# A change to a kernel

A Trainium2 kernel in raw Bass for eight cores. Each change is traced through the code before it is run; then its result is given, and at the end why.

## The inputs

From the reference program:

~~~python
D_MODEL = 1024
BATCH = 8
SEQ = 2048
DEPTH = 4
N_META = 16
EXPAND = 2
D_INNER = EXPAND * D_MODEL
POOL_WINDOWS = (2, 4, 8, 16)
N_POOL_GROUPS = len(POOL_WINDOWS)
POOL_GROUP = D_INNER // N_POOL_GROUPS
GLA_HEADS = 4
GLA_DK_TOTAL = D_INNER // 2
GLA_DK = GLA_DK_TOTAL // GLA_HEADS
GLA_DV = D_INNER // GLA_HEADS
GATE_RANK = 16
GATE_TAU = 16.0
CHUNK = 64
EPS = 1e-6
N_POOL_LAYERS = (DEPTH + 1) // 2
N_GLA_LAYERS = DEPTH // 2
GLA_IN = 2 * GLA_DK_TOTAL + 2 * D_INNER + GATE_RANK
kernel_name = "hybrid_pool_gla_meta_trunk"
def setup_inputs(seed: int = 0) -> dict:
    key = jax.random.key(seed)
    ks = jax.random.split(key, 16)
    f32 = jnp.float32
    nrm = lambda k, shape, s: jax.random.normal(k, shape, f32) * s
    return {
        "x": nrm(ks[0], (BATCH, SEQ, D_MODEL), 1.0),
        "meta": nrm(ks[1], (N_META, D_MODEL), 1.0),
        "final_norm": 1.0 + nrm(ks[2], (D_MODEL,), 0.02),
        "pool_norm": 1.0 + nrm(ks[3], (N_POOL_LAYERS, D_MODEL), 0.02),
        "pool_w_in": nrm(ks[4], (N_POOL_LAYERS, D_MODEL, 2 * D_INNER), D_MODEL ** -0.5),
        "pool_w_grp": nrm(ks[5], (N_POOL_LAYERS, N_POOL_GROUPS, POOL_GROUP, POOL_GROUP), POOL_GROUP ** -0.5),
        "pool_scale": 1.0 + nrm(ks[6], (N_POOL_LAYERS, D_INNER), 0.02),
        "pool_w_out": nrm(ks[7], (N_POOL_LAYERS, D_INNER, D_MODEL), D_INNER ** -0.5),
        "gla_norm": 1.0 + nrm(ks[8], (N_GLA_LAYERS, D_MODEL), 0.02),
        "gla_w_in": nrm(ks[9], (N_GLA_LAYERS, D_MODEL, GLA_IN), D_MODEL ** -0.5),
        "gla_w_gate2": nrm(ks[10], (N_GLA_LAYERS, GATE_RANK, GLA_DK_TOTAL), GATE_RANK ** -0.5),
        "gla_b_gate": nrm(ks[11], (N_GLA_LAYERS, GLA_DK_TOTAL), 0.1),
        "gla_head_norm": 1.0 + nrm(ks[12], (N_GLA_LAYERS, D_INNER), 0.02),
        "gla_w_out": nrm(ks[13], (N_GLA_LAYERS, D_INNER, D_MODEL), D_INNER ** -0.5),
    }
~~~

## The kernel

This version passes the check below. Parts that the changes do not touch are left out, as marked.

~~~python
from contextlib import ExitStack
import heapq
import numpy as np
import concourse.bass as bass
import concourse.mybir as mybir
from concourse.bass_utils import run_bass_kernel_spmd
F32 = mybir.dt.float32
BF16 = mybir.dt.bfloat16
AF = mybir.ActivationFunctionType
ALU = mybir.AluOpType
D = 1024
SEQ = 2048
NMETA = 16
L = SEQ + NMETA
NT = 17
DI = 2048
WINS = (2, 4, 8, 16)
EPS = 1e-6
ENGS = ("pe", "act", "dve", "pool", "sp")
class Buf:
    __slots__ = ("name", "lw", "rd", "psum", "lo", "hi", "phase", "over")
    def __init__(self, name, psum=False, lo=None, hi=None, phase=None):
        self.name = name
        self.lw = None
        self.rd = []
        self.psum = psum
        self.lo, self.hi, self.phase = lo, hi, phase
        self.over = []
class Op:
    __slots__ = ("i", "eng", "fn", "deps", "dur", "tail", "sem", "bytes", "idx", "semval", "done", "prio", "users", "nd", "vc", "start", "lat", "port", "boost")
class Prog:
    SEM = 120.0
    PE_SLACK = 200.0
    DMA_NS_PER_BYTE = 1.0 / 270.0
    DMA_FIX = 2200.0
    def __init__(self):
        self.ops = []
        self.dsems = {}
        self.boost = 0.0
    def _touch(self, op, reads, writes):
        deps = {}
        def need(o, raw):
            if o is None or o is op:
                return
            deps[o.i] = deps.get(o.i, False) or raw
# ... lines 46 to 69 left out
    def _new(self, eng, fn, reads, writes, dur, tail):
        op = Op()
        op.i = len(self.ops)
        op.eng, op.fn, op.dur, op.tail = eng, fn, dur, tail
        op.sem, op.bytes, op.lat, op.port, op.boost = None, 0, 0.0, False, self.boost
        op.prio = (op.i, op.i)
        self.ops.append(op)
        self._touch(op, reads, writes)
        return op
    def op(self, eng, fn, reads, writes, dur, tail=150.0, port=False):
        o = self._new(eng, fn, reads, writes, dur, tail)
        o.port = port
        return o
    def dma(self, queue, sem, fn, reads, writes, nbytes, lat=0.0):
        op = self._new(queue, fn, reads, writes, 570.0 if queue == "pool" else 60.0, 0.0)
        op.lat = lat
        op.sem, op.bytes = sem, nbytes
        self.dsems.setdefault(sem, 0)
        return op
# ... lines 89 to 103 left out
        def release(o):
            t = 0.0
            for d in o.deps:
                do = ops[d]
                lat = self.SEM + (self.PE_SLACK if o.eng == "pe" else 0.0)
                if do.eng == o.eng and do.sem is None:
                    lat = 0.0
                t = max(t, do.done + lat)
            heapq.heappush(future[o.eng], (t, o.prio, o.i))
# ... lines 113 to 232 left out
    def emit(self, nc, E):
        esem = {e: E(nc.semaphore("s_" + e)) for e in ENGS}
        dsem = {s: E(nc.semaphore("d_" + s)) for s in self.dsems}
        block = E(nc.Block())
        def replay(e, h):
            for waits, o in self.q[e]:
                for k, v in waits.items():
                    h.wait_ge(esem[k] if k in esem else dsem[k], v)
                ins = o.fn(h)
                if ins is None:
                    continue
                if o.sem is not None:
                    ins.then_inc(dsem[o.sem], 16)
                else:
                    ins.then_inc(esem[e], 1)
        @block.tensor
        def _(h):
            replay("pe", h)
        @block.scalar
        def _(h):
            replay("act", h)
        @block.vector
        def _(h):
            replay("dve", h)
        @block.gpsimd
        def _(h):
            replay("pool", h)
        @block.sync
        def _(h):
            replay("sp", h)
def host_consts():
    c = np.zeros((128, 512), np.float32)
    c[:, 320:336] = np.tile(np.concatenate([np.triu(np.ones((16, 16), np.float32)), np.zeros((16, 16), np.float32)]), (4, 1))
    c[:, 0:128] = c[:, 128:256] = np.triu(np.ones((128, 128), np.float32))
    inv = np.ones((4, 16), np.float32)
    for g, w in enumerate(WINS):
        for t in range(16):
            inv[g, t] = float(w) / min(t + 1, w)
    c[:, 256:320] = inv.reshape(1, 64)
    return c
BLOCKS = [([0, 1], 0, 144)] + [([2 * k, 2 * k + 1], 144 + 256 * (k - 1), 256) for k in range(1, 8)] + [([16], 1936, 128)]
NB = len(BLOCKS)
BOOST = 8000.0
LAZY = 4
LZ = (1,)
FT = NB - 2
FB = NB - 2
GROUPS = (1, 3, 2, 0)
LAG = {2: 2, 4: 2, 8: 4, 16: 4}
def tile_col0(i):
    return 0 if i == 0 else NMETA + (i - 1) * 128
def free_n(ap):
    n = 1
    for s in ap.shape[1:]:
        n *= s
    return n
def build(n_layers=4):
    nc = bass.Bass("TRN2", target_bir_lowering=False, dynamic_dma_scratch_size=4096)
    dt = lambda name, shape: nc.dram_tensor(name, shape, F32, kind="ExternalInput").ap()
# ... lines 292 to 298 left out
    out = nc.dram_tensor("out", [128, 8 * SEQ], F32, kind="ExternalOutput").ap()
    P = Prog()
    es = ExitStack()
    E = es.enter_context
    sb = lambda name, shape, dtype: E(nc.sbuf_tensor(name, shape, dtype))
    hS = sb("h", [128, 8 * L], F32)
    hB = [hS[:, 8 * c0:8 * (c0 + n)].rearrange("p (k n) -> p k n", k=8) for _, c0, n in BLOCKS]
    hnT = sb("hnT", [128, 8, L], BF16)
    Wt = [[sb("W%d%d" % (s, p), [128, 4096], BF16) for p in range(4)] for s in range(2)]
# ... lines 308 to 315 left out
    gT = sb("gT", [128, 40], F32)
    epsc = sb("epsc", [128, 1], F32)
    Wglr = sb("Wglr", [128, 8, 32], BF16)
    wg2 = sb("wg2", [128, 512], BF16)
# ... lines 320 to 323 left out
    PS = [E(nc.psum_tensor("ps%d" % i, [128, 512], F32)) for i in range(8)]
    bank = [Buf("bank%d" % i, psum=True) for i in range(8)]
    hb = [Buf("h%d" % i) for i in range(NB)]
    hnTb = [Buf("hnT%d" % i) for i in range(NT)]
    Wb = [[[Buf("W%d%d%d" % (s, p, q)) for q in range(4)] for p in range(4)] for s in range(2)]
    b_vec, b_gT = Buf("vec"), Buf("gT")
    b_glrT = [Buf("glrT%d" % i) for i in range(NB)]
    b_wglr, b_wg2 = Buf("wglr"), [Buf("wg2a"), Buf("wg2b")]
    b_sqA = Buf("sqA")
    b_sqh_, b_sql_ = [Buf("sqh0"), Buf("sqh1")], [Buf("sql0"), Buf("sql1")]
    plan = [
        ("Eq", 0, F32, [128, 2, 256]), ("Ek", 2048, F32, [128, 2, 256]),
        ("qe0", 4096, BF16, [128, 2, 256]), ("qe1", 5120, BF16, [128, 2, 256]),
        ("ke0", 6144, BF16, [128, 2, 256]), ("ke1", 7168, BF16, [128, 2, 256]),
        ("kd0", 8192, BF16, [128, 2, 2, 128]), ("kd1", 9216, BF16, [128, 2, 2, 128]),
        ("vb0", 10240, BF16, [128, 512]), ("vb1", 11264, BF16, [128, 512]), ("vb2", 12288, BF16, [128, 512]),
        ("el0", 13312, F32, [128, 2, 2]), ("el1", 13344, F32, [128, 2, 2]),
        ("el2", 13376, F32, [128, 2, 2]), ("el3", 13408, F32, [128, 2, 2]),
        ("U0", 13440, F32, [128, 4, 272]), ("S0", 13440, F32, [128, 512]), ("S1", 15488, F32, [128, 512]),
        ("SB", 17792, F32, [128, 4, 272]), ("la", 17792, F32, [128, 2, 256]), ("Sb00", 19840, BF16, [128, 512]), ("Sb01", 20864, BF16, [128, 512]),
        ("sg0", 22144, F32, [128, 2, 256]), ("gs0", 22144, F32, [128, 2, 256]),
        ("sg1", 24192, F32, [128, 2, 256]), ("gs1", 24192, F32, [128, 2, 256]),
        ("Y0", 26240, BF16, [128, 4, 256]), ("sz0", 26240, BF16, [128, 4, 256]),
        ("Y1", 28288, BF16, [128, 4, 256]), ("sz1", 28288, BF16, [128, 4, 256]),
        ("Y2", 30336, BF16, [128, 4, 256]), ("sz2", 30336, BF16, [128, 4, 256]),
        ("U1", 32384, F32, [128, 4, 272]), ("onesf", 0, F32, [128, 128]), ("sqT", 22144, F32, [128, 8, 128]), ("yt", 32384, F32, [128, 4, 256]),
        ("SA", 36736, F32, [128, 4, 272]), ("o2", 36736, BF16, [128, 4, 128]), ("o2s", 37760, F32, [128, 2, 128]),
        ("rs", 38784, F32, [128, 256]), ("os", 39808, BF16, [128, 256]), ("am0", 40320, BF16, [128, 256]),
        ("am1", 41088, BF16, [128, 256]), ("Sb10", 41600, BF16, [128, 512]), ("Sb11", 42624, BF16, [128, 512]),
    ]
    ARENA = 43648
    arena = sb("arena", [128, ARENA // 4], F32)
    base = nc.sbuf_base - ARENA
    A, T = {}, {}
    for name, lo, dtype, shape in plan:
        size = (2 if dtype == BF16 else 4) * int(np.prod(shape[1:]))
        T[name] = nc.alloc_sbuf_tensor_at(name, shape, dtype, offset=base + lo)
        b = Buf(name, lo=lo, hi=lo + size)
        for c in A.values():
            if b.lo < c.hi and c.lo < b.hi:
                b.over.append(c)
                c.over.append(b)
        A[name] = b
    def mm(reads, writes, lst, side=1):
        dur = 0.0
        for o_, l_, r_, st, sp_ in lst:
            dur += max(28.0, (free_n(r_) / 2.4 + 2.5) / side)
        def fn(e):
            ins = None
            for o_, l_, r_, st, sp_ in lst:
                ins = e.matmul(o_, lhsT=l_, rhs=r_, start=st, stop=sp_)
            return ins
        P.op("pe", fn, reads, writes, dur, 170.0)
    def act(reads, writes, out_, in_, func, scale=1.0, bias=0.0, psum=False):
        dur = free_n(in_) / 1.2 + (165.0 if psum else 200.0)
        for v in (scale, bias):
            if not isinstance(v, float):
                dur += 93.0
        kw = {}
        if not (isinstance(bias, float) and bias == 0.0):
            kw["bias"] = bias
        return P.op("act", lambda e: e.activation(out=out_, in_=in_, func=func, scale=scale, **kw), reads, writes, dur, 60.0)
    def dve_dur(n):
        return n / 0.96 + 150.0
    def stt(reads, writes, out_, a, s, b, op0, op1):
        P.op("dve", lambda e: e.scalar_tensor_tensor(out=out_, in0=a, scalar=s, in1=b, op0=op0, op1=op1),
             reads, writes, dve_dur(free_n(out_)) + (0.0 if isinstance(s, float) else 55.0), 40.0, not any(b_.psum for b_ in reads))
    def tt(eng, reads, writes, out_, a, b, op):
        n = free_n(out_)
        P.op(eng, lambda e: e.tensor_tensor(out=out_, in0=a, in1=b, op=op), reads, writes,
             dve_dur(n) if eng == "dve" else n * 1.95 + 180.0, 60.0, not any(b_.psum for b_ in reads))
    def copy(eng, reads, writes, out_, a):
        n = free_n(out_)
        P.op(eng, lambda e: e.tensor_copy(out=out_, in_=a), reads, writes,
             dve_dur(n) if eng == "dve" else n * 1.0 + 190.0, 60.0, eng == "pool")
    def dma(queue, sem, out_, in_, reads, writes, nbytes):
        P.dma(queue, sem, lambda q: q.dma_start(out=out_, in_=in_), reads, writes, nbytes)
    b_tri, b_iw, b_seg, b_kem, b_mtri = Buf("tri"), Buf("iw"), Buf("seg"), Buf("kem"), Buf("mtri")
    b_ones, b_eps, b_nb = Buf("ones"), Buf("eps"), Buf("nb")
    P.op("dve", lambda e: e.memset(ones[:], 1.0), [], [b_ones], 100.0)
    P.op("dve", lambda e: e.memset(epsc[:], EPS), [], [b_eps], 100.0)
    P.op("pool", lambda e: e.memset(kem[:], 0.0), [], [b_kem], 300.0)
    P.op("pool", lambda e: e.memset(seg[:], 1.0), [], [b_seg], 600.0)
    P.op("pool", lambda e: e.memset(seg[:, :].rearrange("p (s m) -> p s m", s=4)[:, :, 0:1], 0.0), [], [b_seg], 200.0)
    def warm(k):
        mm([b_ones], [bank[0]], [(PS[0][:, 0:128], ones[:], ones[:], True, True) for _ in range(k)])
    pscale = lambda j, c: vec[:, 16 * j + c:16 * j + c + 1]
    hnorm = lambda j, c: vec[:, 32 + 16 * j + c:32 + 16 * j + c + 1]
    def load_x(bi):
        tiles, c0, n = BLOCKS[bi]
        dma("pool", "x%d" % bi, hS[:, 8 * c0:8 * (c0 + n)], x[:, 8 * c0:8 * (c0 + n)], [], [hb[bi]], 128 * 8 * n * 4)
    units = [(li, u) for li in range(n_layers) for u in range(4)]
    def wload(ui, p, c0, c1, dst, name, bufs, after=None):
        op = P.dma("pool", name, lambda q: q.dma_start(out=dst, in_=wpack[ui][:, c0:c1]), [], bufs, 128 * (c1 - c0) * 4)
        if after is not None:
            op.deps[after.i] = True
        return op
    wg_at = {}
    pend = []
    def last_pe():
        return next(o for o in reversed(P.ops) if o.eng == "pe")
    def quarter(ui, p, c, q, dq=None):
        s = ui % 2
        d = q if dq is None else dq
        def go():
            wload(ui, p, c, c + 1024, Wt[s][p][:, 1024 * d:1024 * d + 1024], "W%d%d%d" % (s, p, d), [Wb[s][p][d]], last_pe())
        pend.append((ui, go))
    def pump(k):
        for _ in range(min(k, len(pend))):
            pend.pop(0)[1]()
    def load_unit(ui):
        if ui >= len(units):
            return
        li, u = units[ui]
        s = ui % 2
        W = Wt[s]
        if li % 2 == 0:
            if ui == 0:
                wg_at[ui] = (Wt[1][2][:, 2048:4096], Wb[1][2][2:4])
                load_x(0)
                load_x(1)
                wload(ui, 2, 0, 2048, wg_at[ui][0], "Wg", Wb[1][2][2:4])
                def piece(p, q):
                    wload(ui, p, 4096 * p + 2048 * q, 4096 * p + 2048 * q + 2048, W[p][:, 2048 * q:2048 * q + 2048],
                          "Wi%d%d" % (p, q), Wb[s][p][2 * q:2 * q + 2])
                piece(3, 0)
                piece(3, 1)
                load_x(2)
                piece(1, 0)
                piece(1, 1)
                load_x(3)
                wload(ui, 2, 8192, 12288, W[2][:], "Wi2", Wb[s][2])
                for i in range(4, NB):
                    load_x(i)
            else:
                wg_at[ui] = (W[2][:, 0:2048], Wb[s][2][0:2])
                for q in range(4):
                    quarter(ui, 3, 12288 + 1024 * q, q)
                for q in range(2):
                    quarter(ui, 2, 1024 * q, q)
                for q in range(4):
                    quarter(ui, 1, 4096 + 1024 * q, q)
        else:
            for p in range(4):
                for q in range(4):
                    quarter(ui, p, 4096 * p + 1024 * q, q)
    later = []
    def defer(k, fn):
        later.append([k, fn])
    def slot():
        due = []
        for it in later:
            it[0] -= 1
            if it[0] <= 0:
                due.append(it)
        for it in due:
            later.remove(it)
        for it in due:
            it[1]()
    rot = [0]
    projs = [(0, 1, 2, 3)]
    def proj_bank():
        b = projs[0][rot[0] % len(projs[0])]
        rot[0] += 1
        return b
    orot = [0]
    outs = [(4, 5, 6)]
    def out_bank():
        b = outs[0][orot[0] % len(outs[0])]
        orot[0] += 1
        return b
    statb = [7]
    def fold(ui, part):
        s = ui % 2
        W = Wt[s]
# ... lines 499 to 513 left out
    def fold_later(ui):
        if ui < len(units) and units[ui][0] % 2 == 0:
            for part in range(4):
                defer(part + 1, lambda part=part: fold(ui, part))
    def norm1(bi, eng="pool", after=None, direct=False):
        tiles, c0, n = BLOCKS[bi]
        hts = [hnTb[t_] for t_ in tiles]
# ... lines 521 to 540 left out
    def norm2(li, bi):
        tiles, c0, n = BLOCKS[bi]
        hts = [hnTb[t_] for t_ in tiles]
        k_ = bi % 2
# ... lines 545 to 565 left out
        else:
            a0 = max(c0, NMETA)
            o0 = a0 - c0
            for kc in range(8):
                stt([hb[bi], b_rb, b_gT], [halves[bi][kc // 4] if bi >= FT else hb[bi]], hB[bi][:, kc, o0:n], hB[bi][:, kc, o0:n], gT[:, 32 + kc:33 + kc], r[:, o0:n],
                    ALU.mult, ALU.mult)
                if bi >= FT and kc % 4 == 3:
                    dma("sp", "out%d%d" % (bi, kc // 4), out[:, 8 * (a0 - NMETA):8 * (c0 + n - NMETA)].rearrange("p (k n) -> p k n", k=8)[:, kc - 3:kc + 1, :],
                        hB[bi][:, kc - 3:kc + 1, o0:n], [halves[bi][kc // 4]], [], 128 * 4 * n * 4)
            ov = out[:, 8 * (a0 - NMETA):8 * (c0 + n - NMETA)].rearrange("p (k n) -> p k n", k=8)
            if bi < FT:
                dma("sp", "out%d" % (bi % 4), ov, hB[bi][:, :, o0:n], [hb[bi]], [], 128 * 8 * n * 4)
    def glr_block(bi):
        tiles, c0, n = BLOCKS[bi]
        b = proj_bank() if statb[0] is None else statb[0]
        mm([hnTb[t_] for t_ in tiles] + [b_wglr], [bank[b]],
           [(PS[b][32 * q:32 * q + 32, 0:n], Wglr[:, 2 * q + e_, :], hnT[:, 2 * q + e_, c0:c0 + n], e_ == 0, e_ == 1)
            for e_ in range(2) for q in range(4)], 2)
        act([bank[b]], [b_glrT[bi]], glrT[:, c0:c0 + n], PS[b][:, 0:n], AF.Copy, psum=True)
    def lazy(li, step, second):
        bi = LAZY + step - second
        if li - 1 not in LZ or not LAZY <= bi < NB:
            return
        if second:
            norm2(li, bi)
        else:
            norm1(bi)
    def after_block(li, bi):
        if li in LZ and bi >= LAZY:
            return
        norm1(bi, "pool", None, li == n_layers - 1 and bi >= FB)
        def rest():
            norm2(li + 1 if li + 1 < n_layers else 4, bi)
            if li + 1 < n_layers and (li + 1) % 2 == 1:
                defer(2, lambda: glr_block(bi))
        defer(3, rest)
    def gla_consts(j):
        dma("pool", "wglr", Wglr[:, :, :], wglrp[j].rearrange("p (kc n) -> p kc n", kc=8), [hb[NB - 1]], [b_wglr], 128 * 8 * 32 * 4)
        for hd in range(2):
            load_wg2(j, hd)
    def load_wg2(j, hd):
        k = hd % 2
        dma("pool", "wg2%d" % k, wg2[:, k * 256:(k + 1) * 256], wg2p[j][:, hd * 256:(hd + 1) * 256], [b_wglr], [b_wg2[k]], 128 * 1024)
    def resid(bi, Wo, wb, y, yb, lo):
        tiles, c0, n = BLOCKS[bi]
        w = n - lo
        for g in range(4):
            b = out_bank()
            po = PS[b][:, 0:2 * w].rearrange("p (f m) -> p f m", f=2)
            mm([yb] + wb, [bank[b]],
               [(po[:, f, :], Wo[:, kc, (2 * g + f) * 128:(2 * g + f + 1) * 128], y[:, kc, lo:n], kc == 0, kc == 3)
                for f in range(2) for kc in range(4)])
            hh = hB[bi][:, 2 * g:2 * g + 2, lo:n]
            tt("dve", [bank[b], hb[bi]], [hb[bi]], hh, hh, po, ALU.add)
    def pool_layer(li, ui0):
        j = li // 2
        projs[0] = (0, 1, 2, 3)
        outs[0] = (4, 5, 6)
        statb[0] = 7
        for gi in range(4):
            ui = ui0 + gi
            u = GROUPS[gi]
            w = WINS[u]
            s = ui % 2
            W = Wt[s]
            Wc = W[0][:, :].rearrange("p (kc n) -> p kc n", kc=8)
            Wz = W[1][:, :].rearrange("p (k kc n) -> p k kc n", k=2, kc=8)
            Wo = W[2][:, :].rearrange("p (oc n) -> p oc n", oc=4)
            def pool_block(bi, gi=gi, ui=ui, s=s, Wo=Wo, w=w, u=u, Wc=Wc, Wz=Wz):
                tiles, c0, n = BLOCKS[bi]
                rd = [hnTb[t_] for t_ in tiles]
                Un = "U%d" % ((gi * NB + bi) % 2)
                Uo = "U%d" % ((gi * NB + bi + 1) % 2)
                Yn = "Y%d" % ((gi * NB + bi) % 3)
                U, Up, Y = T[Un], T[Uo], T[Yn]
                def zproj(ks=(0, 1)):
                    for k in ks:
                        b = proj_bank()
                        pz = PS[b][:, 0:2 * n].rearrange("p (f m) -> p f m", f=2)
                        mm(rd + Wb[s][1][2 * k:2 * k + 2], [bank[b]],
                           [(pz[:, f, :], Wz[:, k, kc, f * 128:(f + 1) * 128], hnT[:, kc, c0:c0 + n], kc == 0, kc == 7)
                            for f in range(2) for kc in range(8)])
                        sg = T["sg%d" % k]
                        sgb = A["sg%d" % k]
                        act([bank[b]], [sgb], sg[:, :, 0:n], pz, AF.Exp, scale=-1.0, psum=True)
                        act([sgb], [sgb], sg[:, :, 0:n], sg[:, :, 0:n], AF.Ln, bias=1.0)
                        act([sgb], [sgb], sg[:, :, 0:n], sg[:, :, 0:n], AF.Exp, scale=-1.0)
                        tt("dve", [bank[b], sgb], [A[Yn]], Y[:, 2 * k:2 * k + 2, 0:n], pz, sg[:, :, 0:n], ALU.mult)
                def uproj(ks=(0, 1)):
                    if 0 not in ks:
                        pass
                    elif bi == 0:
                        P.op("pool", lambda e, U=U: e.memset(U[:, :, 0:16], 0.0), [], [A[Un]], 200.0)
                    else:
                        pn = BLOCKS[bi - 1][2]
                        copy("pool", [A[Uo]], [A[Un]], U[:, :, 0:16], Up[:, :, pn:pn + 16])
                    for k in ks:
                        b = proj_bank()
                        pu = PS[b][:, 0:2 * n].rearrange("p (f m) -> p f m", f=2)
                        mm(rd + Wb[s][0], [bank[b]],
                           [(pu[:, f, :], Wc[:, kc, (2 * k + f) * 128:(2 * k + f + 1) * 128], hnT[:, kc, c0:c0 + n], kc == 0, kc == 7)
                            for f in range(2) for kc in range(8)])
                        for f in range(2):
                            act([bank[b], b_vec], [A[Un]], U[:, 2 * k + f, 16:16 + n], pu[:, f, :], AF.Copy,
                                scale=pscale(j, u * 4 + 2 * k + f), psum=True)
                def chain():
                    def finish():
                        resid(bi, Wo, Wb[s][2], Y, A[Yn], 0)
                        if gi == 3:
                            after_block(li, bi)
                        if bi == NB - 1:
                            load_unit(ui + 2)
                    e_ = 16 + n
                    steps = {2: [], 4: [("SA", "U", 14, 1), ("SB", "SA", 16, 2)],
                             8: [("SA", "U", 10, 1), ("SB", "SA", 12, 2), ("SA", "SB", 16, 4)],
                             16: [("SA", "U", 2, 1), ("SB", "SA", 4, 2), ("SA", "SB", 8, 4), ("SB", "SA", 16, 8)]}[w]
                    fin = None
                    for dst, src, a, d in steps:
                        sn = Un if src == "U" else src
                        tt("pool", [A[sn]], [A[dst]], T[dst][:, :, a:e_], T[sn][:, :, a:e_], T[sn][:, :, a - d:e_ - d], ALU.add)
                        fin = dst
                    if w == 2:
                        fin = "SA" if bi % 2 else "SB"
                        tt("pool", [A[Un]], [A[fin]], T[fin][:, :, 16:e_], U[:, :, 15:e_ - 1], U[:, :, 16:e_], ALU.subtract)
                        if bi == 0:
                            P.op("pool", lambda e, fin=fin: e.memset(T[fin][:, :, 16:17], 0.0), [], [A[fin]], 200.0)
                        F = T[fin]
                        stt([A[fin], A[Yn]], [A[Yn]], Y[:, :, 0:n], F[:, :, 16:e_], 0.5, Y[:, :, 0:n], ALU.mult, ALU.mult)
                        defer(LAG[w], finish)
                        return
                    F = T[fin]
                    if bi == 0:
                        iw = invw[:, u * 16:u * 16 + 16].unsqueeze(1).to_broadcast([128, 4, 16])
                        tt("dve", [A[fin], b_iw], [A[fin]], F[:, :, 16:32], F[:, :, 16:32], iw, ALU.mult)
                    stt([A[fin], A[Un]], [A[fin]], F[:, :, 16:e_], F[:, :, 16:e_], 1.0 / w, U[:, :, 16:e_], ALU.mult, ALU.subtract)
                    tt("dve", [A[fin], A[Yn]], [A[Yn]], Y[:, :, 0:n], F[:, :, 16:e_], Y[:, :, 0:n], ALU.mult)
                    defer(LAG[w], finish)
                return zproj, uproj, chain
            if li == 0 and gi == 0:
                norm1(0, "dve")
                norm2(0, 0)
                warm(130)
                norm1(1, "dve")
                norm2(0, 1)
                for part in range(4):
# ... lines 711 to 713 left out
            for bi, (zproj, uproj, chain) in enumerate(parts):
# ... lines 715 to 748 left out
                    fold_later(ui + 1)
                if gi == 1 and bi == 0 and li + 1 < n_layers:
                    gla_consts((li + 1) // 2)
    kds = [[[Buf("kd%d%d%d" % (p_, dc, i_)) for i_ in range(2)] for dc in range(2)] for p_ in range(2)]
    def gla_layer(li, ui0):
        j = li // 2
        last = li == n_layers - 1
        steps = [(hd, bi) for hd in range(4) for bi in range(NB)]
        NS = len(steps)
        la, Eq, Ek = T["la"], T["Eq"], T["Ek"]
        prev_el = [None]
        b_kds = kds
        def offs_of(bi):
            tiles, c0, n = BLOCKS[bi]
            return [(t_, tile_col0(t_) - c0, NMETA if t_ == 0 else 128) for t_ in tiles]
        def weights(hd):
            s = (ui0 + hd) % 2
            W = Wt[s]
            return s, [W[0][:, 0:2048].rearrange("p (kc n) -> p kc n", kc=8), W[0][:, 2048:4096].rearrange("p (kc n) -> p kc n", kc=8),
                       W[1][:, :].rearrange("p (kc n) -> p kc n", kc=8), W[2][:, :].rearrange("p (kc n) -> p kc n", kc=8),
                       W[3][:, :].rearrange("p (oc n) -> p oc n", oc=4)]
        def gates(k_):
            if k_ >= NS:
                return
            hd, bi = steps[k_]
            tiles, c0, n = BLOCKS[bi]
            el, b_el = T["el%d" % (k_ % 4)], A["el%d" % (k_ % 4)]
            gb = proj_bank()
            pg = PS[gb][:, 0:2 * n].rearrange("p (f m) -> p f m", f=2)
            mm([b_glrT[bi], b_wg2[hd % 2]], [bank[gb]],
               [(pg[:, dc, :], wg2[:, (hd % 2) * 256 + dc * 128:(hd % 2) * 256 + (dc + 1) * 128], glrT[:, c0:c0 + n], True, True)
                for dc in range(2)])
            for dc in range(2):
                act([bank[gb], b_nb], [A["la"]], la[:, dc, 0:n], pg[:, dc, :], AF.Exp, scale=-1.0,
                    bias=nbias[:, j * 8 + hd * 2 + dc:j * 8 + hd * 2 + dc + 1], psum=True)
            act([A["la"]], [A["la"]], la[:, :, 0:n], la[:, :, 0:n], AF.Ln, bias=1.0)
            if n == 256:
                P.op("dve", lambda e: e.tensor_tensor_scan(
                    out=Eq[:, :, :].rearrange("p a b -> p (a b)"), data0=seg[:, :], data1=la[:, :, :].rearrange("p a b -> p (a b)"),
                    initial=0.0, op0=ALU.mult, op1=ALU.add), [A["la"], b_seg], [A["Eq"]], 512 * 2 / 0.96 + 154.0, 40.0, True)
            else:
                for dc in range(2):
                    for t_, o, m in offs_of(bi):
                        P.op("dve", lambda e, dc=dc, o=o, m=m: e.tensor_tensor_scan(
                            out=Eq[:, dc, o:o + m], data0=ones[:, 0:m], data1=la[:, dc, o:o + m], initial=0.0, op0=ALU.mult, op1=ALU.add),
                            [A["la"], b_ones], [A["Eq"]], m * 2 / 0.96 + 154.0, 40.0, True)
            act([A["Eq"]], [A["Ek"]], Ek[:, :, 0:n], Eq[:, :, 0:n], AF.Exp, scale=1.0 / 16)
            act([A["Eq"]], [A["Eq"]], Eq[:, :, 0:n], Eq[:, :, 0:n], AF.Exp, scale=-1.0 / 16)
            for k, (t_, o, m) in enumerate(offs_of(bi)):
                copy("pool", [A["Eq"]], [b_el], el[:, :, k:k + 1], Eq[:, :, o + m - 1:o + m])
            if bi == NB - 1 and hd < 2:
                load_wg2(j, hd + 2)
        def qk(k_, which):
            if k_ >= NS:
                return
            hd, bi = steps[k_]
            s, (Wq, Wk, Wv, Wz, Wo) = weights(hd)
            tiles, c0, n = BLOCKS[bi]
            par = k_ % 2
            rd = [hnTb[t_] for t_ in tiles]
            qe, ke, kd = T["qe%d" % par], T["ke%d" % par], T["kd%d" % par]
            b_qe, b_ke = A["qe%d" % par], A["ke%d" % par]
            for dst, bd, Wm in (((ke, b_ke, Wk),), ((qe, b_qe, Wq),))[which]:
                b = proj_bank()
                pq = PS[b][:, 0:2 * n].rearrange("p (f m) -> p f m", f=2)
                mm(rd + Wb[s][0], [bank[b]],
                   [(pq[:, dc, :], Wm[:, kc, dc * 128:(dc + 1) * 128], hnT[:, kc, c0:c0 + n], kc == 0, kc == 7)
                    for dc in range(2) for kc in range(8)])
                if dst is qe:
                    stt([bank[b], A["Eq"]], [bd], qe[:, :, 0:n], pq, 0.0625, Eq[:, :, 0:n], ALU.mult, ALU.mult)
                else:
                    tt("dve", [bank[b], A["Ek"]], [bd], ke[:, :, 0:n], pq, Ek[:, :, 0:n], ALU.mult)
                    for dc in range(2):
                        if n == 256:
                            P.dma("sp", "kd%d%d" % (par, dc), lambda q, dc=dc: q.dma_start_transpose(out=kd[:, dc, :, :], in_=ke[:, dc, :]),
                                  [b_ke], b_kds[par][dc], 65536, 1000.0)
                        elif n == 144:
                            if dc == 0:
                                copy("pool", [b_ke], [b_kem], kem[:, :, :, 0:16], ke[:, :, 0:16].unsqueeze(2).to_broadcast([128, 2, 4, 16]))
                            for i_, src in enumerate((kem[:, dc, :, :].rearrange("p a b -> p (a b)"), ke[:, dc, 16:144])):
                                P.dma("sp", "kd%d%d%d" % (par, dc, i_), lambda q, dc=dc, i_=i_, src=src: q.dma_start_transpose(
                                    out=kd[:, dc, i_:i_ + 1, :], in_=src),
                                    [b_kem if i_ == 0 else b_ke], [b_kds[par][dc][i_]], 32768, 1000.0)
        def v(k_):
            hd, bi = steps[k_]
            s, (Wq, Wk, Wv, Wz, Wo) = weights(hd)
            tiles, c0, n = BLOCKS[bi]
            rd = [hnTb[t_] for t_ in tiles]
            for t_, o, m in offs_of(bi):
                b = proj_bank()
                vn = "vb%d" % (t_ % 3)
                if t_ == 0:
                    mm(rd + Wb[s][1], [bank[b]],
                       [(PS[b][32 * q:32 * q + 32, :], hnT[:, 2 * q + e_, 0:32], Wv[:, 2 * q + e_, :], e_ == 0, e_ == 1)
                        for e_ in range(2) for q in range(4)], 4)
                else:
                    mm(rd + Wb[s][1], [bank[b]],
                       [(PS[b][:, :], hnT[:, kc, c0 + o:c0 + o + 128], Wv[:, kc, :], kc == 0, kc == 7) for kc in range(8)])
                act([bank[b]], [A[vn]], T[vn][:, :], PS[b][:, :], AF.Copy, psum=True)
        def z(k_):
            hd, bi = steps[k_]
            s, (Wq, Wk, Wv, Wz, Wo) = weights(hd)
            tiles, c0, n = BLOCKS[bi]
            rd = [hnTb[t_] for t_ in tiles]
            sz, b_sz = T["sz%d" % (k_ % 3)], A["sz%d" % (k_ % 3)]
            for k in range(2):
                b = proj_bank()
                pz = PS[b][:, 0:2 * n].rearrange("p (f m) -> p f m", f=2)
                mm(rd + Wb[s][2], [bank[b]],
                   [(pz[:, f, :], Wz[:, kc, (2 * k + f) * 128:(2 * k + f + 1) * 128], hnT[:, kc, c0:c0 + n], kc == 0, kc == 7)
                    for f in range(2) for kc in range(8)])
                gs, gsb = T["gs%d" % k], A["gs%d" % k]
                act([bank[b]], [gsb], gs[:, :, 0:n], pz, AF.Exp, scale=-1.0, psum=True)
                act([gsb], [gsb], gs[:, :, 0:n], gs[:, :, 0:n], AF.Ln, bias=1.0)
                act([gsb], [gsb], gs[:, :, 0:n], gs[:, :, 0:n], AF.Exp, scale=-1.0)
                for f in range(2):
                    stt([bank[b], gsb, b_vec], [b_sz], sz[:, 2 * k + f, 0:n], pz[:, f, :], hnorm(j, hd * 4 + 2 * k + f), gs[:, f, 0:n],
                        ALU.mult, ALU.mult)
        def att(k_):
            hd, bi = steps[k_]
            tiles, c0, n = BLOCKS[bi]
            par = k_ % 2
            qe, ke, am, b_am = T["qe%d" % par], T["ke%d" % par], T["am%d" % par], A["am%d" % par]
            todo = [x for x in offs_of(bi) if not (last and x[0] == 0)]
            lhs = lambda t_, o, dc: kem[:, dc, :, :].rearrange("p a b -> p (a b)") if t_ == 0 else ke[:, dc, o:o + 128]
            mm([A["ke%d" % par], A["qe%d" % par]] + ([b_kem] if bi == 0 else []), [bank[3]],
               [(PS[3][:, o:o + m], lhs(t_, o, dc), qe[:, dc, o:o + m], dc == 0, dc == 1) for t_, o, m in todo for dc in range(2)])
            if n == 256:
                tt("dve", [bank[3], b_tri], [b_am], am[:, 0:n], PS[3][:, 0:n], tri[:, 0:n], ALU.mult)
            else:
                for t_, o, m in todo:
                    mk, b_mk = (mtri, b_mtri) if t_ == 0 else (tri, b_tri)
                    tt("dve", [bank[3], b_mk], [b_am], am[:, o:o + m], PS[3][:, o:o + m], mk[:, 0:m], ALU.mult)
        def core(k_, k):
            hd, bi = steps[k_]
            t_, o, m = offs_of(bi)[k]
            par = k_ % 2
            qe, am = T["qe%d" % par], T["am%d" % par]
            b_qe, b_am = A["qe%d" % par], A["am%d" % par]
            sz, b_sz = T["sz%d" % (k_ % 3)], A["sz%d" % (k_ % 3)]
            vn = "vb%d" % (t_ % 3)
            vb = T[vn]
            yt, o2, o2s, os = T["yt"], T["o2"], T["o2s"], T["os"]
            if not (last and t_ == 0):
                po = PS[5][:, 0:4 * m].rearrange("p (f m) -> p f m", f=4)
                lst = []
                sn = ["Sb%d%d" % ((t_ + 1) % 2, dc) for dc in range(2)]
                for ec in range(4):
                    lst.append((po[:, ec, :], vb[:, ec * 128:(ec + 1) * 128], am[:, o:o + m], True, t_ == 0))
                    if t_ > 0:
                        for dc in range(2):
                            lst.append((po[:, ec, :], T[sn[dc]][:, ec * 128:(ec + 1) * 128], qe[:, dc, o:o + m], False, dc == 1))
                mm([A[vn], b_am, b_qe] + ([A[x] for x in sn] if t_ > 0 else []), [bank[5]], lst)
                act([bank[5]], [A["o2"]], o2[:, :, 0:m], po, AF.Square, psum=True)
                tt("dve", [bank[5], b_sz], [A["yt"]], yt[:, :, o:o + m], po, sz[:, :, o:o + m], ALU.mult)
                if not (last and hd == 3 and bi >= FT):
                    tt("pool", [A["o2"]], [A["o2s"]], o2s[:, :, 0:m], o2[:, 0:2, 0:m], o2[:, 2:4, 0:m], ALU.add)
                    tt("pool", [A["o2s"]], [A["os"]], os[:, o:o + m], o2s[:, 0, 0:m], o2s[:, 1, 0:m], ALU.add)
        def rowsum(k_, k):
            hd, bi = steps[k_]
            t_, o, m = offs_of(bi)[k]
            mm([A["o2"], b_ones], [bank[3]], [(PS[3][:, o:o + m], ones[:], T["o2"][:, ec, 0:m], ec == 0, ec == 3) for ec in range(4)])
        def kv(k_, k):
            hd, bi = steps[k_]
            t_, o, m = offs_of(bi)[k]
            if t_ == NT - 1:
                return
            par = k_ % 2
            kd = T["kd%d" % par]
            el, b_el = T["el%d" % (k_ % 4)], A["el%d" % (k_ % 4)]
            vn = "vb%d" % (t_ % 3)
            vb = T[vn]
            for dc in range(2):
                b = out_bank()
                S, b_S = T["S%d" % dc], A["S%d" % dc]
                sn = "Sb%d%d" % (t_ % 2, dc)
                mm([b_kds[par][dc][k], A[vn]], [bank[b]], [(PS[b][:, :], kd[:, dc, k, :], vb[:, :], True, True)])
                if t_ == 0:
                    copy("dve", [bank[b]], [b_S], S[:, :], PS[b][:, :])
                else:
                    pe_, pk_, pb_ = prev_el[0]
                    stt([bank[b], b_S, pb_], [b_S], S[:, :], S[:, :], pe_[:, dc, pk_:pk_ + 1], PS[b][:, :], ALU.mult, ALU.add)
                act([b_S, b_el], [A[sn]], T[sn][:, :], S[:, :], AF.Copy, scale=el[:, dc, k:k + 1])
            prev_el[0] = (el, k, b_el)
        def scale(k_):
            hd, bi = steps[k_]
            tiles, c0, n = BLOCKS[bi]
            lo = NMETA if last and bi == 0 else 0
            sz, b_sz = T["sz%d" % (k_ % 3)], A["sz%d" % (k_ % 3)]
            yt, os, rs = T["yt"], T["os"], T["rs"]
            direct = last and hd == 3 and bi >= FT
            if direct:
                rowsum(k_, len(tiles) - 1)
            else:
                mm([A["os"], b_ones], [bank[3]], [(PS[3][:, lo:n], ones[:], os[:, lo:n], True, True)])
            act([bank[3], b_eps], [A["rs"]], rs[:, lo:n], PS[3][:, lo:n], AF.Ln, scale=1.0 / 512, bias=epsc[:, 0:1], psum=True)
            act([A["rs"]], [A["rs"]], rs[:, lo:n], rs[:, lo:n], AF.Exp, scale=-0.5)
            tt("dve" if direct and bi == NB - 1 else "pool", [A["yt"], A["rs"]], [b_sz], sz[:, :, lo:n], yt[:, :, lo:n],
               rs[:, lo:n].unsqueeze(1).to_broadcast([128, 4, n - lo]), ALU.mult)
        gates(0)
        qk(0, 0)
        slot()
        qk(0, 1)
        gates(1)
        slot()
        projs[0] = (0, 1, 2, 4)
        outs[0] = (6, 7)
        statb[0] = None if last else 3
        for k_, (hd, bi) in enumerate(steps):
            ui = ui0 + hd
            nt = len(BLOCKS[bi][0])
            z(k_)
            slot()
            if hd == 0:
                lazy(li, bi, 1)
                lazy(li, bi, 0)
            att(k_)
            v(k_)
            kv(k_, 0)
            slot()
            core(k_, 0)
            qk(k_ + 1, 0)
            if nt > 1:
                kv(k_, 1)
                if last and hd == 3 and bi >= FT:
                    rowsum(k_, 0)
            qk(k_ + 1, 1)
            slot()
            if nt > 1:
                core(k_, 1)
            gates(k_ + 2)
            defer(1, lambda k_=k_: scale(k_))
            def finish(k_=k_, hd=hd, bi=bi, ui=ui):
                s, (Wq, Wk, Wv, Wz, Wo) = weights(hd)
                resid(bi, Wo, Wb[s][3], T["sz%d" % (k_ % 3)], A["sz%d" % (k_ % 3)], NMETA if last and bi == 0 else 0)
                if hd == 3:
                    after_block(li, bi)
                if bi == NB - 1:
                    load_unit(ui + 2)
            defer(2, finish)
            if last and k_ == NS - 1:
                P.op("dve", lambda e: e.memset(T["onesf"][:], 1.0), [], [A["onesf"]], 150.0)
            pump(2)
            if bi == 4:
                assert len([x for x in pend if x[0] == ui + 1]) <= 8
                fold_later(ui + 1)
            if bi == NB - 1:
                assert not pend
    P.op("act", lambda e: e.activation(out=epsc[:], in_=epsc[:], func=AF.Copy), [b_eps], [b_eps], 100.0)
    dma("sp", "gT", gT[:], gainT[:, :], [], [b_gT], 20480)
    dma("sp", "vec", vec[:], vecp[:, :], [], [b_vec], 40960)
    dma("sp", "cst3", invw[:], cst[:, 256:320], [], [b_iw], 32768)
    warm(140)
    load_unit(0)
    dma("pool", "cst2", tri[:], cst[:, 0:256], [hb[NB - 1]], [b_tri], 131072)
    dma("pool", "cst4", mtri[:], cst[:, 320:336], [hb[NB - 1]], [b_mtri], 8192)
    P.op("dve", lambda e: e.tensor_scalar(out=nbias[:], in0=vec[:, 64:80], scalar1=-1.0, scalar2=None, op0=ALU.mult),
         [b_vec, hb[3]], [b_nb], 100.0)
    load_unit(1)
    for li in range(n_layers):
# ... lines 1009 to 1020 left out
    tail.sem, tail.fn = None, (lambda e: None)
    P.q["sp"].append((fin, tail))
    P.emit(nc, E)
    es.close()
    build.prog = P
    return nc
_NC_CACHE = {}
def prep_inputs(x, meta, final_norm, pool_norm, pool_w_in, pool_w_grp, pool_scale, pool_w_out,
# ... lines 1029 to 1034 left out
    for li in range(4):
        j = li // 2
        for gi in range(4):
            W = wp[4 * li + gi]
# ... lines 1039 to 1076 left out
def tokens_of(o):
    parts = []
    for _, c0, n in BLOCKS:
        a, b = max(c0, NMETA) - NMETA, c0 + n - NMETA
        parts.append(o[:, 8 * a:8 * b].reshape(128, 8, b - a))
    return np.concatenate(parts, axis=2).transpose(2, 1, 0).reshape(SEQ, D)
def kernel(x, meta, final_norm, pool_norm, pool_w_in, pool_w_grp, pool_scale, pool_w_out,
           gla_norm, gla_w_in, gla_w_gate2, gla_b_gate, gla_head_norm, gla_w_out, _n_layers=4, _cores=8):
    shared, xr = prep_inputs(x, meta, final_norm, pool_norm, pool_w_in, pool_w_grp, pool_scale, pool_w_out,
                             gla_norm, gla_w_in, gla_w_gate2, gla_b_gate, gla_head_norm, gla_w_out)
    if _n_layers not in _NC_CACHE:
        _NC_CACHE[_n_layers] = build(_n_layers)
    nc = _NC_CACHE[_n_layers]
    in_maps = [dict(shared, x=xr[b]) for b in range(_cores)]
    res = run_bass_kernel_spmd(nc, in_maps, core_ids=list(range(_cores)))
    return np.stack([tokens_of(res.results[b]["out"]) for b in range(_cores)], axis=0)
~~~

## The check

Each version is built for the chip and then run in the instruction-level simulator with its race detector on. The run must end, and the outputs must be finite and agree with the reference within bounds. A version can fail by a data race, a semaphore race, a deadlock, NaN or inf, wrong values, a read of memory that it has not written, or a refusal by the build. The simulator fills memory that was never written with NaN and refuses most reads of bytes that still belong to an earlier tile.

## Change 1, to the kernel above

~~~diff
--- before.py
+++ after.py
@@ -349,7 +349,12 @@
         ("U1", 32384, F32, [128, 4, 272]), ("onesf", 0, F32, [128, 128]), ("sqT", 22144, F32, [128, 8, 128]), ("yt", 32384, F32, [128, 4, 256]),
         ("SA", 36736, F32, [128, 4, 272]), ("o2", 36736, BF16, [128, 4, 128]), ("o2s", 37760, F32, [128, 2, 128]),
         ("rs", 38784, F32, [128, 256]), ("os", 39808, BF16, [128, 256]), ("am0", 40320, BF16, [128, 256]),
-        ("am1", 41088, BF16, [128, 256]), ("Sb10", 41600, BF16, [128, 512]), ("Sb11", 42624, BF16, [128, 512]),
+        ("am1", 41088, BF16, [128, 256]),
+        ("gs2", 32384, F32, [128, 2, 256]), ("gs3", 34432, F32, [128, 2, 256]),
+        ("sq0", 36736, BF16, [128, 512]), ("y0", 37760, BF16, [128, 512]), ("y1", 38784, BF16, [128, 512]),
+        ("st0", 40832, F32, [128, 1]), ("st1", 40864, F32, [128, 1]),
+        ("yT00", 26240, BF16, [128, 4, 128]), ("yT01", 27264, BF16, [128, 4, 128]), ("yT10", 28288, BF16, [128, 4, 128]),
+        ("yT11", 29312, BF16, [128, 4, 128]), ("yT20", 30336, BF16, [128, 4, 128]), ("yT21", 31360, BF16, [128, 4, 128]), ("Sb10", 41600, BF16, [128, 512]), ("Sb11", 42624, BF16, [128, 512]),
     ]
     ARENA = 43648
     arena = sb("arena", [128, ARENA // 4], F32)
@@ -364,6 +369,7 @@
                 b.over.append(c)
                 c.over.append(b)
         A[name] = b
+    yTT = [nc.alloc_sbuf_tensor_at("yTT%d" % i, [128, 2, 4, 128], BF16, offset=base + 26240 + 2048 * i) for i in range(3)]
     def mm(reads, writes, lst, side=1):
         dur = 0.0
         for o_, l_, r_, st, sp_ in lst:
@@ -612,8 +618,8 @@
         for g in range(4):
             b = out_bank()
             po = PS[b][:, 0:2 * w].rearrange("p (f m) -> p f m", f=2)
-            mm([yb] + wb, [bank[b]],
-               [(po[:, f, :], Wo[:, kc, (2 * g + f) * 128:(2 * g + f + 1) * 128], y[:, kc, lo:n], kc == 0, kc == 3)
+            mm(yb + wb, [bank[b]],
+               [(po[:, f, :], Wo[:, kc, (2 * g + f) * 128:(2 * g + f + 1) * 128], y(kc), kc == 0, kc == 3)
                 for f in range(2) for kc in range(4)])
             hh = hB[bi][:, 2 * g:2 * g + 2, lo:n]
             tt("dve", [bank[b], hb[bi]], [hb[bi]], hh, hh, po, ALU.add)
@@ -670,7 +676,7 @@
                                 scale=pscale(j, u * 4 + 2 * k + f), psum=True)
                 def chain():
                     def finish():
-                        resid(bi, Wo, Wb[s][2], Y, A[Yn], 0)
+                        resid(bi, Wo, Wb[s][2], lambda kc: Y[:, kc, 0:n], [A[Yn]], 0)
                         if gi == 3:
                             after_block(li, bi)
                         if bi == NB - 1:
@@ -761,6 +767,8 @@
         def offs_of(bi):
             tiles, c0, n = BLOCKS[bi]
             return [(t_, tile_col0(t_) - c0, NMETA if t_ == 0 else 128) for t_ in tiles]
+        def tok(bi):
+            return BLOCKS[bi][2] == 256
         def weights(hd):
             s = (ui0 + hd) % 2
             W = Wt[s]
@@ -850,6 +858,18 @@
             s, (Wq, Wk, Wv, Wz, Wo) = weights(hd)
             tiles, c0, n = BLOCKS[bi]
             rd = [hnTb[t_] for t_ in tiles]
+            if tok(bi):
+                for k in range(2):
+                    b = proj_bank()
+                    o = 128 * k
+                    mm(rd + Wb[s][2], [bank[b]], [(PS[b][:, :], hnT[:, kc, c0 + o:c0 + o + 128], Wz[:, kc, :], kc == 0, kc == 7) for kc in range(8)])
+                    gn = "gs%d" % (2 * (k_ % 2) + k)
+                    gs, gsb = T[gn][:, :, :].rearrange("p a b -> p (a b)"), A[gn]
+                    act([bank[b]], [gsb], gs, PS[b][:, :], AF.Exp, scale=-1.0, psum=True)
+                    act([gsb], [gsb], gs, gs, AF.Ln, bias=1.0)
+                    act([gsb], [gsb], gs, gs, AF.Exp, scale=-1.0)
+                    tt("dve", [bank[b], gsb], [gsb], gs, PS[b][:, :], gs, ALU.mult)
+                return
             sz, b_sz = T["sz%d" % (k_ % 3)], A["sz%d" % (k_ % 3)]
             for k in range(2):
                 b = proj_bank()
@@ -861,9 +881,7 @@
                 act([bank[b]], [gsb], gs[:, :, 0:n], pz, AF.Exp, scale=-1.0, psum=True)
                 act([gsb], [gsb], gs[:, :, 0:n], gs[:, :, 0:n], AF.Ln, bias=1.0)
                 act([gsb], [gsb], gs[:, :, 0:n], gs[:, :, 0:n], AF.Exp, scale=-1.0)
-                for f in range(2):
-                    stt([bank[b], gsb, b_vec], [b_sz], sz[:, 2 * k + f, 0:n], pz[:, f, :], hnorm(j, hd * 4 + 2 * k + f), gs[:, f, 0:n],
-                        ALU.mult, ALU.mult)
+                tt("dve", [bank[b], gsb], [b_sz], sz[:, 2 * k:2 * k + 2, 0:n], pz, gs[:, :, 0:n], ALU.mult)
         def att(k_):
             hd, bi = steps[k_]
             tiles, c0, n = BLOCKS[bi]
@@ -889,6 +907,22 @@
             vn = "vb%d" % (t_ % 3)
             vb = T[vn]
             yt, o2, o2s, os = T["yt"], T["o2"], T["o2s"], T["os"]
+            if tok(bi):
+                sn = ["Sb%d%d" % ((t_ + 1) % 2, dc) for dc in range(2)]
+                mm([A[vn], b_am, b_qe] + [A[x] for x in sn], [bank[5]],
+                   [(PS[5][:, :], am[:, o:o + 128], vb[:, :], True, False)]
+                   + [(PS[5][:, :], qe[:, dc, o:o + 128], T[sn[dc]][:, :], False, dc == 1) for dc in range(2)])
+                st, b_st = T["st%d" % k], A["st%d" % k]
+                P.op("act", lambda e: e.activation(out=T["sq0"][:], in_=PS[5][:, :], func=AF.Square, accum_out=st[:, 0:1]),
+                     [bank[5]], [A["sq0"], b_st], 620.0, 60.0)
+                act([b_st, b_eps], [b_st], st[:, 0:1], st[:, 0:1], AF.Ln, scale=1.0 / 512, bias=epsc[:, 0:1])
+                act([b_st], [b_st], st[:, 0:1], st[:, 0:1], AF.Exp, scale=-0.5)
+                gn = "gs%d" % (2 * (k_ % 2) + k)
+                y, b_y = T["y%d" % k], A["y%d" % k]
+                stt([bank[5], b_st, A[gn]], [b_y], y[:, :], PS[5][:, :], st[:, 0:1], T[gn][:, :, :].rearrange("p a b -> p (a b)"), ALU.mult, ALU.mult)
+                yn = "yT%d%d" % (k_ % 3, k)
+                P.dma("sp", yn, lambda q: q.dma_start_transpose(out=T[yn][:, :, :], in_=y[:, :]), [b_y], [A[yn]], 131072, 200.0)
+                return
             if not (last and t_ == 0):
                 po = PS[5][:, 0:4 * m].rearrange("p (f m) -> p f m", f=4)
                 lst = []
@@ -932,6 +966,8 @@
             prev_el[0] = (el, k, b_el)
         def scale(k_):
             hd, bi = steps[k_]
+            if tok(bi):
+                return
             tiles, c0, n = BLOCKS[bi]
             lo = NMETA if last and bi == 0 else 0
             sz, b_sz = T["sz%d" % (k_ % 3)], A["sz%d" % (k_ % 3)]
@@ -958,6 +994,12 @@
             ui = ui0 + hd
             nt = len(BLOCKS[bi][0])
             z(k_)
+            if bi == 0:
+                s = ui % 2
+                for q in range(4):
+                    wo = Wt[s][3][:, 1024 * q:1024 * q + 1024]
+                    P.op("dve", lambda e, wo=wo, q=q, hd=hd: e.tensor_scalar(out=wo, in0=wo, scalar1=hnorm(j, hd * 4 + q), scalar2=None, op0=ALU.mult),
+                         [Wb[s][3][q], b_vec], [Wb[s][3][q]], 450.0, 40.0)
             slot()
             if hd == 0:
                 lazy(li, bi, 1)
@@ -970,8 +1012,6 @@
             qk(k_ + 1, 0)
             if nt > 1:
                 kv(k_, 1)
-                if last and hd == 3 and bi >= FT:
-                    rowsum(k_, 0)
             qk(k_ + 1, 1)
             slot()
             if nt > 1:
@@ -980,12 +1020,18 @@
             defer(1, lambda k_=k_: scale(k_))
             def finish(k_=k_, hd=hd, bi=bi, ui=ui):
                 s, (Wq, Wk, Wv, Wz, Wo) = weights(hd)
-                resid(bi, Wo, Wb[s][3], T["sz%d" % (k_ % 3)], A["sz%d" % (k_ % 3)], NMETA if last and bi == 0 else 0)
+                n = BLOCKS[bi][2]
+                lo = NMETA if last and bi == 0 else 0
+                if tok(bi):
+                    resid(bi, Wo, Wb[s][3], lambda kc: yTT[k_ % 3][:, :, kc, :], [A["yT%d0" % (k_ % 3)], A["yT%d1" % (k_ % 3)]], 0)
+                else:
+                    sz = T["sz%d" % (k_ % 3)]
+                    resid(bi, Wo, Wb[s][3], lambda kc: sz[:, kc, lo:n], [A["sz%d" % (k_ % 3)]], lo)
                 if hd == 3:
                     after_block(li, bi)
                 if bi == NB - 1:
                     load_unit(ui + 2)
-            defer(2, finish)
+            defer(4 if tok(bi) else 2, finish)
             if last and k_ == NS - 1:
                 P.op("dve", lambda e: e.memset(T["onesf"][:], 1.0), [], [A["onesf"]], 150.0)
             pump(2)
~~~

### Trace

1. Hunks, in the diff's order.
 - Plan: adds gs2, gs3, sq0, y0, y1, st0, st1 and six yT tiles inside the existing arena.
 - `yTT`: three bare views over the yT pairs, base + 26240 + 2048*i.
 - `resid`: takes a function `y(kc)` and a list of buffers. The pool caller is adapted.
 - `tok(bi)`: true where n == 256, so bi 1..7.
 - `z`: a token-major branch writing gs(2*(k_%2)+k). The other branch drops hnorm.
 - `core`: a token-major branch using bank 5, sq0, st, y and a DMA transpose into yT.
 - `scale`: returns at once for tok blocks.
 - Main loop: Wo is scaled by hnorm at bi == 0, the early rowsum is removed, and finish is deferred by 4 for tok blocks.

2. Plan bytes. st0 is 40832..40836 and st1 is 40864..40868. am0 ends at 40320+512 = 40832 and am1 starts at 41088, so both sit in a gap. sq0 36736..37760 covers o2. y0 37760..38784 covers o2s. y1 38784..39808 covers rs and ends where os starts. gs2 is 32384..34432 and gs3 is 34432..36480. yt is [128,4,256] F32 at 32384, so it spans 32384..36480. Together gs2 and gs3 cover yt exactly. The arena stays 43648, so space is unchanged.

3. yTT against yT. yT00 26240 and yT01 27264 are yTT0's two halves, and yT10/yT11 at 28288/29312 are yTT1's. A [4,128] bf16 half is 1024 bytes, so `yTT[i][:, k, kc, :]` is yT(i)(k)[:, kc, :]. finish names both yT buffers as reads, so the bare view is tracked under those names.

4. `resid` shapes. For tok, rhs is [128,2,128] with a row step of 512 elements, and the output `po[:, f, :]` is [128,256]. Both have 256 elements per partition. The Trainium skill does not say that the ranks must match, and the ISA operands are step/count pairs. The number of streamed elements agrees; builder acceptance is a small residual doubt.

5. Token-major z. lhsT is hnT[:, kc, 128 tokens] and rhs is Wz[:, kc, :] with 512 columns. The output is one full bank of 2 KiB, legal. Exp, Ln(+1) and Exp(-) give sigmoid, and times z gives silu in gs. The dve op has one PSUM input. This closes.

6. Token-major core. `am[:, o:o+128]` is [source, target]. As stationary operand against vb it gives target x dv. The qe halves against Sb add the state term. Flags are True, False, False over the whole bank, so one group clears the bits once. For tile t_ the state is Sb(t_+1)%2, written by kv of tile t_-1. In step 1, tile 1's core needs Sb from tile 0 and has index (1+1)%2 = 0, as before. This closes.

7. Statistics. Square with accum_out sums 512 columns. Ln with scale 1/512 and bias eps, then Exp of -0.5, gives rsqrt. stt computes po*st*gs with one PSUM input, a [P,1] scalar in SBUF and a SBUF tensor. The bf16 output y goes to the sp transpose, a 2-byte dtype, SBUF destination, 128 partitions. The kd transposes are on the same sp queue, so there is one transposing stream.

8. hnorm moved onto Wo. `Wt[s][3]` is [128, 4, 1024] as (oc n), so quarter q is row block oc = q, and hnorm(j, hd*4+q) is its per-partition gain. It is emitted at bi == 0 after z(k_), and the first resid of the unit is emitted later in finish. `assert not pend` at the preceding NB-1 step puts the unit's loads before it. It runs once per head. Non-tok blocks also drop hnorm from sz, so all blocks agree. This closes.

9. Removed rowsum(k_, 0). It served bi == 7 under `direct`. scale(7) now returns. `direct` remains only for bi == 8, one tile, where rowsum(k_, 0) is still called inside scale. This closes.

10. Deferral of 4. Three slots pass per step. finish(k_) runs at the first slot of step k_+2. The slot index (k_+2)%3 differs from k_%3, and core(k_+3) comes later. finish(7) runs in step 9 at slot 1, finish(8) in step 9 at slot 2, so load_unit follows both. This closes. The tail into the next layer passes through left-out lines of pool_layer.

11. Lifetime of yt against gs2/gs3. Is yt live when z of the next step writes? Step k_ = 0, hd 0, bi 0 is non-tok with n = 144. core(0,0) and core(0,1) write `yt[:, :, o:o + m]`. Then `defer(1, lambda k_=k_: scale(k_))` queues the reader for the next slot(). Step k_ = 1 starts with `z(k_)`, before its first `slot()`. There tok(1) is true and 2*(1%2)+k gives gs2 and gs3. Its Exp, Ln, Exp and dve multiply write all 512 floats of each, bytes 32384..36480. Only then does slot() call scale(0), whose tt reads `yt[:, :, lo:n]` from those same bytes.

12. Could dependency tracking rescue this? In program order the sequence is yt write, gs2/gs3 write, yt read. `b.over` can make gs2 wait for earlier yt accesses, but scale(0)'s read is not yet recorded when z(1) is emitted. The exact edges in _touch are left out. If the read is ordered after the overlapping write, it gets silu(z) of block 1 instead of o times silu(z) of block 0. If the read has no edge to that write, the two are unordered, which is a race. Neither way guarantees the right data.

13. How often? hd 0: k_ = 0, next 1, odd, hit. hd 1: k_ = 9, next 10, even, uses gs0/gs1, no hit. hd 2: k_ = 18, next 19, hit. hd 3: k_ = 27, next 28, no hit. For bi 8 the next step is bi 0, which is non-tok and writes gs0/gs1, so yt survives. Two of four heads are therefore wrong in block 0, in both GLA layers.

14. Size of the error. scale(0) multiplies by rs = 1/rms(o), so the substituted value is silu(z)/rms(o) of unrelated tokens, finite and of full size. It enters hB block 0 through Wo, and in layer 3 it reaches tokens 0..127 of out directly. Corrupted meta and first-tile hidden values also feed k and v of later layers. No NaN source appears, since gs is fully written.

15. Remaining places. os at 39808 has no new overlap. rs against y1 is written and read within one scale call. sq0 against o2 matters only for bi 8 and bi 0: o2's readers are emitted inside core, or for the direct last step in scale(35), before any further tok core.

16. Weighing. The clobber of yt by gs2/gs3 is fixed by the emission order, at the first head of the first GLA layer. The forecast is finite but wrong outputs. The alternative is a race report, if the hidden _touch leaves yt's read unordered with the overlapping write.

Verdict before the run: it gives wrong values (chance of passing: 5 in 100).

### Result

The version read memory that it had not written, or went out of bounds.

~~~text
RuntimeError: Attempt to read data for sbuf tensor yt_78 (id: 70) accessed memory that's potentially conflicting with
  - gs2_86 (line 365, 
~~~

## Trying a fix

Step 11 found this: yt_78 is read by scale(0) after z(1) filled gs2_86; the cut message names that overlap. Counting the pair by block spares yt in every head. The same ownership slip threatens yTT, read but written only through yT tensors, so the transpose should write yTT.

~~~diff
--- before.py
+++ after.py
@@ -864,5 +864,5 @@
                     o = 128 * k
                     mm(rd + Wb[s][2], [bank[b]], [(PS[b][:, :], hnT[:, kc, c0 + o:c0 + o + 128], Wz[:, kc, :], kc == 0, kc == 7) for kc in range(8)])
-                    gn = "gs%d" % (2 * (k_ % 2) + k)
+                    gn = "gs%d" % (2 * ((bi + 1) % 2) + k)
                     gs, gsb = T[gn][:, :, :].rearrange("p a b -> p (a b)"), A[gn]
                     act([bank[b]], [gsb], gs, PS[b][:, :], AF.Exp, scale=-1.0, psum=True)
@@ -918,9 +918,9 @@
                 act([b_st, b_eps], [b_st], st[:, 0:1], st[:, 0:1], AF.Ln, scale=1.0 / 512, bias=epsc[:, 0:1])
                 act([b_st], [b_st], st[:, 0:1], st[:, 0:1], AF.Exp, scale=-0.5)
-                gn = "gs%d" % (2 * (k_ % 2) + k)
+                gn = "gs%d" % (2 * ((bi + 1) % 2) + k)
                 y, b_y = T["y%d" % k], A["y%d" % k]
                 stt([bank[5], b_st, A[gn]], [b_y], y[:, :], PS[5][:, :], st[:, 0:1], T[gn][:, :, :].rearrange("p a b -> p (a b)"), ALU.mult, ALU.mult)
                 yn = "yT%d%d" % (k_ % 3, k)
-                P.dma("sp", yn, lambda q: q.dma_start_transpose(out=T[yn][:, :, :], in_=y[:, :]), [b_y], [A[yn]], 131072, 200.0)
+                P.dma("sp", yn, lambda q: q.dma_start_transpose(out=yTT[k_ % 3][:, k, :, :], in_=y[:, :]), [b_y], [A[yn]], 131072, 200.0)
                 return
             if not (last and t_ == 0):
~~~

Block 1 now takes gs0 and gs1 in all four heads; gs2 and gs3 are first written at block 2, after scale of block 0, and last read at block 6, before block 8 writes yt. The transpose and resid share yTT under the tracked yT names. No space is added. The left-out norm code, now reached in another order by the deferral of 4, could still hide a fault. Chance of passing: 70 in 100.

The patched version passed the check.

The run confirms that the patched version passes the simulator check; it was not run on a chip. The pair counted by block cures the fault. What it gives up is some alternation: blocks 7 and 8 of a head and blocks 0 and 1 of the next all take `gs0` and `gs1`. The `yTT` hunk was not tested alone, so its need is not proven. No other printed place needs mending.

## Why change 1 failed

The check decides: the simulator refuses most reads of bytes that still belong to another tile, here `gs2`. Before the change, no printed buffer of the GLA layer shared bytes with `yt`; of the printed plan only the pool layer's `U1` did, so a deferred `scale` was safe within the layer.

A chip would be harmed too: from the emission order, `scale(0)` gets gate values of block 1, or races with them if the left-out `_touch` adds no edge (not run).

The trace in hindsight. Steps 11 to 13 reached the cause, and their step numbers and bytes recount correctly. Step 16 went wrong: "The forecast is finite but wrong outputs." It assumed that the bad read would execute and reach the comparison. `yt` and `gs2` are separate `alloc_sbuf_tensor_at` tensors over the same bytes, so the refusal comes before any output. Step 12 weighed only overwritten data and a race and left this third outcome out.

Step 3 is incomplete: "so the bare view is tracked under those names." That is true of the order only: those names order the operations in the kernel's own bookkeeping. They do not change the tensor under which the bytes are written. The DMA wrote `T[yn]` while `resid` read `yTT`, a different tensor over the same bytes. The patched version writes through `yTT`, so it does not have this mismatch; no run shows whether the check would have refused it, and a chip would find the right bytes either way.

Step 6 has a slip that does not bear on the failure: "In step 1, tile 1's core needs Sb from tile 0". `BLOCKS` puts tiles 0 and 1 in block 0, so the core of tile 1 runs in step 0 and takes the branch that is not token-major; step 1 holds tiles 2 and 3. Step 8 leans on `assert not pend` for every head, but the printed assert is in `gla_layer`; for the first head of a layer the step before lies in `pool_layer`, partly in left-out lines.

To carry over. When a new buffer is laid over an old one in a hand-placed arena, compare the emission points of its writes with the span from the old buffer's write to its last, perhaps deferred, reader, for both parities of the step index. If a write falls inside that span, forecast the simulator's refusal before wrong values; treat a read under an alias that did not write the bytes as a likely refusal too.
